# A change to a kernel

A Trainium2 kernel in raw Bass for eight cores. Each change is traced through the code before it is run; then its result is given, and at the end why.

## The inputs

From the reference program:

~~~python
D_MODEL = 1024
BATCH = 1
SEQ = 256
DEPTH = 2
N_A_LAYERS = DEPTH // 2
N_B_LAYERS = DEPTH - N_A_LAYERS
HG_HEADS = 8
HG_DK = D_MODEL // HG_HEADS
HG_DV = D_MODEL // HG_HEADS
HG_CHUNK = 32
SW_Q_HEADS = 16
SW_KV_HEADS = 4
SW_HEAD_DIM = D_MODEL // SW_Q_HEADS
SW_GROUP = SW_Q_HEADS // SW_KV_HEADS
SW_WINDOW = 128
ROPE_THETA = 500000.0
ROPE_DIMS = SW_HEAD_DIM // 4
PEER_HEADS = 8
PEER_NKEYS = 128
PEER_EXPERTS = PEER_NKEYS * PEER_NKEYS
PEER_QDIM = 256
PEER_HALF = PEER_QDIM // 2
PEER_TOPK = 16
PEER_TOKEN_BLOCK = 128
DN_ALPHA = (2.0 * DEPTH) ** 0.25
DN_BETA = (8.0 * DEPTH) ** -0.25
LN_EPS = 1e-5
RMS_EPS = 1e-6
kernel_name = "yoco_hgrn2_swa_sink_peer_deepnorm"
F32 = jnp.float32
_drawn_inputs = setup_inputs
def setup_inputs(seed: int = 0) -> dict:
    key = jax.random.key(seed)
    ks = jax.random.split(key, 20)
    D = D_MODEL
    HGW = HG_HEADS * HG_DK
    nrm = jax.random.normal
    x = nrm(ks[0], (BATCH, SEQ, D), F32)
    positions = (jnp.arange(SEQ, dtype=jnp.int32)[None, :]
                 + jax.random.randint(ks[1], (BATCH, 1), 0, SEQ, dtype=jnp.int32))
    col_scale = jnp.concatenate([jnp.ones((2 * HGW,), F32), DN_BETA * jnp.ones((HGW,), F32),
                                 jnp.ones((HGW,), F32)]) * (D ** -0.5)
    hg_w_in = nrm(ks[2], (N_A_LAYERS, D, 4 * HGW), F32) * col_scale
    hg_lb = 0.1 * nrm(ks[3], (N_A_LAYERS + 1, HGW), F32)
    hg_norm_w = 1.0 + 0.02 * nrm(ks[4], (N_A_LAYERS, HG_HEADS * HG_DV), F32)
    hg_w_o = nrm(ks[5], (N_A_LAYERS, HG_HEADS * HG_DV, D), F32) * ((HG_HEADS * HG_DV) ** -0.5) * DN_BETA
    sw_w_q = nrm(ks[6], (N_B_LAYERS, D, SW_Q_HEADS * SW_HEAD_DIM), F32) * (D ** -0.5)
    sw_sinks = 0.5 * nrm(ks[7], (N_B_LAYERS, SW_Q_HEADS), F32)
    sw_w_o = nrm(ks[8], (N_B_LAYERS, SW_Q_HEADS * SW_HEAD_DIM, D), F32) * ((SW_Q_HEADS * SW_HEAD_DIM) ** -0.5) * DN_BETA
    kvw = SW_KV_HEADS * SW_HEAD_DIM
    w_kv = jnp.concatenate([nrm(ks[9], (D, kvw), F32) * (D ** -0.5),
                            nrm(ks[10], (D, kvw), F32) * (D ** -0.5) * DN_BETA], axis=1)
    peer_w_q = nrm(ks[11], (DEPTH, D, PEER_HEADS * PEER_QDIM), F32) * (D ** -0.5)
    peer_sub_keys = nrm(ks[12], (DEPTH, PEER_HEADS, 2, PEER_NKEYS, PEER_HALF), F32) * (PEER_HALF ** -0.5)
    peer_u = nrm(ks[13], (DEPTH, PEER_EXPERTS, D), F32) * (D ** -0.5)
    peer_v = nrm(ks[14], (DEPTH, PEER_EXPERTS, D), F32) * DN_BETA
    ln_mix_g = 1.0 + 0.02 * nrm(ks[15], (DEPTH, D), F32)
    ln_mix_b = 0.02 * nrm(ks[16], (DEPTH, D), F32)
    ln_ffn_g = 1.0 + 0.02 * nrm(ks[17], (DEPTH, D), F32)
    ln_ffn_b = 0.02 * nrm(ks[18], (DEPTH, D), F32)
    return {"x": x, "positions": positions, "hg_w_in": hg_w_in, "hg_lb": hg_lb,
            "hg_norm_w": hg_norm_w, "hg_w_o": hg_w_o, "sw_w_q": sw_w_q, "sw_sinks": sw_sinks,
            "sw_w_o": sw_w_o, "w_kv": w_kv, "peer_w_q": peer_w_q, "peer_sub_keys": peer_sub_keys,
            "peer_u": peer_u, "peer_v": peer_v, "ln_mix_g": ln_mix_g, "ln_mix_b": ln_mix_b,
            "ln_ffn_g": ln_ffn_g, "ln_ffn_b": ln_ffn_b}
def setup_inputs(seed=0):
    import zlib
    import numpy as np
    out = dict(_drawn_inputs(seed))
    spreads = {}
    factors = {'hg_lb': 2.963, 'sw_sinks': 29.238}
    for name, (base, spread) in spreads.items():
        noise = np.random.default_rng([zlib.crc32(name.encode()), seed]).standard_normal(out[name].shape)
        drawn = base * np.exp(spread * noise) if base else spread * noise
        out[name] = __import__('jax').numpy.asarray(drawn.astype(out[name].dtype))
    for name, factor in factors.items():
        out[name] = (out[name] * factor).astype(out[name].dtype)
    return out
~~~

## The kernel

This version passes the check below. Parts that the changes do not touch are left out, as marked.

~~~python
from contextlib import ExitStack
import numpy as np
import concourse.bass as bass
from concourse import mybir
F32 = mybir.dt.float32
F32R = mybir.dt.float32r
I32 = mybir.dt.int32
U32 = mybir.dt.uint32
ALU = mybir.AluOpType
ACT = mybir.ActivationFunctionType
AX = mybir.AxisListType.X
P = 128
CORES = 8
D = 1024
SEQ = 256
OWN = SEQ // CORES
WIN = P + OWN
PAST = SEQ - WIN
DC = D // P
HEADS = 8
CHUNK = 32
NCH = SEQ // CHUNK
FIRST = PAST // CHUNK
CPB = P // CHUNK
PARTS = P // OWN
QUART = D // PARTS
QH = 16
KVH = 4
# ... lines 29 to 47 left out
PI_IN = 3.1415925
ROUND = 12582912.0
UNIT = 2048
RING = 8
XT_PARTS = 4
# ... lines 53 to 67 stand in the diff
LAST_PAIRS, GATES = 6, 12
class Chain:
    def __init__(self, eng, sem):
        self.eng, self.sem, self.n = eng, sem, 0
    def __call__(self, ins):
        self.n += 1
        ins.then_inc(self.sem, 1)
        self.eng.wait_ge(self.sem, self.n)
def build(nc, xT, x_a, x_b, positions, first_key, stream, keys, lb, norm_w, sinks, ln, ln_b, tables_u, tables_v,
          out):
    with ExitStack() as ctx:
        def sb(name, shape, dt=F32):
            return ctx.enter_context(nc.sbuf_tensor(name, shape, dt))
        def sem(name):
            return ctx.enter_context(nc.semaphore(name))
# ... lines 83 to 101 left out
        W = overlaid("ring", [("raw", [P, RING, UNIT], F32)], [("lo", [P, RING, UNIT], F32R)])
# ... lines 103 to 105 left out
        ident, iota = sb("ident", [P, P]), sb("iota", [P, WIN])
# ... lines 107 to 114 left out
        sink_t, norm_t = sb("sink_t", [P, KVH]), sb("norm_t", [P, HEADS])
# ... lines 116 to 118 left out
        B = overlaid(
            "main",
            [("xT_t", [P, DC, SEQ], F32), ("fT", [P, HEADS, SEQ], F32), ("kT", [P, HEADS, SEQ], F32),
             ("decT", [P, HEADS, SEQ], F32), ("qT", [P, HEADS, WIN], F32), ("gT", [P, HEADS, WIN], F32),
             ("v_row", [P, 2, D], F32),
             [[("w_hi", [P, HI_RING, UNIT], F32R), ("xT_hi", [P, DC, SEQ], F32R), ("xT_lo", [P, DC, SEQ], F32R)],
# ... lines 125 to 153 left out
        ps = ctx.enter_context(nc.psum_tensor("ps", [P, 8, 512], F32))
        def banks(b):
            return ps[:, b:b + 2, :].rearrange("p a b -> p (a b)")
        acc_a, acc_b, hps_a, hps_b = banks(0), ps[:, 4, :], banks(6), banks(2)
        acc_1, hps_1 = ps[:, 2, :], banks(0)
        w_in = [sem(f"w_in{i}") for i in range(RING)]
# ... lines 160 to 167 stand in the diff
        dve_own, pool_own = sem("dve_own"), sem("pool_own")
        consts, folds = sem("consts"), sem("folds")
# ... lines 170 to 177 stand in the diff
        par_b_in, b_stats, b_whole = sem("par_b_in"), sem("b_stats"), sem("b_whole")
        var_ready, rstd_ready, row_ready = sem("var_ready"), sem("rstd_ready"), sem("row_ready")
        h_turned, hT_ready, hA_ready, h_spread = (
            sem("h_turned"), sem("hT_ready"), sem("hA_ready"), sem("h_spread"))
        q_copied, sc_ready, sc_copied = sem("q_copied"), sem("sc_ready"), sem("sc_copied")
        mixed_a, q1st_done, q1st_copied, sc1st_ready, sc1st_copied = (
            sem("mixed_a"), sem("q1st_done"), sem("q1st_copied"), sem("sc1st_ready"), sem("sc1st_copied"))
        gate_in, gate_exp, expert_ready = sem("gate_in"), sem("gate_exp"), sem("expert_ready")
        dots, gelus, weights, v_used = sem("dots"), sem("gelus"), sem("weights"), sem("v_used")
        kva_done, kva_read, kvb_copied, kvb_done, kvb_read, aq_read = (
            sem("kva_done"), sem("kva_read"), sem("kvb_copied"), sem("kvb_done"), sem("kvb_read"),
            sem("aq_read"))
        roped, a_turned, a_read = sem("roped"), sem("a_turned"), sem("a_read")
        logits, shifted, exps, probs, p_turned, p_read, a_out, a_copied = (
            sem("logits"), sem("shifted"), sem("exps"), sem("probs"), sem("p_turned"), sem("p_read"),
            sem("a_out"), sem("a_copied"))
        q1_copied, q1_turned, stored = sem("q1_copied"), sem("q1_turned"), sem("stored")
        block = ctx.enter_context(nc.Block())
        def split_hi(act, n):
            u = SPLIT[n]
            act.wait_ge(w_in[u % RING], 16 * (u // RING + 1))
# ... lines 199 to 209 stand in the diff
        def _(sp):
            def load(u):
                if u >= RING:
                    sp.wait_ge(unit_done, u - RING + 1)
                sp.dma_start(ring[:, u % RING, :], stream[u]).then_inc(w_in[u % RING], 16)
# ... lines 215 to 220 left out
            for i in range(XT_PARTS):
                c = slice(i * DC // XT_PARTS, (i + 1) * DC // XT_PARTS)
                sp.dma_start(B.xT_t[:, c, :], xT[:, c, :]).then_inc(xT_in[i], 16)
# ... lines 224 to 232 left out
            sp.wait_ge(o_ready, HEADS // 2)
# ... lines 234 to 258 left out
        def _(pool):
# ... lines 260 to 274 left out
            m3 = B.ones[:].rearrange("p (c i) -> p c i", c=CPB)
            own(pool.affine_select(out=m3, in_=m3, compare_op=ALU.is_ge, fill=0.0, base=0,
                                   pattern=[[CHUNK, CPB], [1, CHUNK]], channel_multiplier=-1))
            own(pool.affine_select(out=m3, in_=m3, compare_op=ALU.is_ge, fill=0.0, base=0,
                                   pattern=[[-CHUNK, CPB], [0, CHUNK]], channel_multiplier=1))
            own(pool.tensor_copy(B.mask_att[:], B.ones[:]))
            own(pool.memset(B.mask_first[:], 1.0))
            own(pool.affine_select(out=B.mask_first[:], in_=B.mask_first[:], compare_op=ALU.is_equal,
                                   fill=0.0, base=0, pattern=[[1, CHUNK]], channel_multiplier=0))
# ... lines 284 to 291 stand in the diff
                    to[:, n % ROWS, :], None, table,
                    bass.IndirectOffsetOnAxis(ap=B.expert[:, u, k:k + 1], axis=0)).then_inc(
                    arrived[n % ROWS], 16)
            def gather_up(layer, g):
                u, first = divmod(g * GROUP, SLOTS)
                if first % TOPK == 0:
                    pool.wait_ge(expert_ready, 2 * u + first // TOPK + 1)
                for k in range(first, first + GROUP):
# ... lines 300 to 303 left out
            def gather_down(layer, g):
                u, first = divmod(g * GROUP, SLOTS)
# ... lines 306 to 317 left out
        def _(pe):
            def unit(u):
                pe.wait_ge(w_in[u % RING], 16 * (u // RING + 1))
                return ring[:, u % RING, :]
            def col_unit(u, dst, act):
                w = unit(u)
                for c in range(2):
                    for dc in range(DC):
                        last = pe.matmul(dst(c), w[:, (c * DC + dc) * P:(c * DC + dc + 1) * P], act[:, dc, :],
                                         start=(dc == 0), stop=(dc == DC - 1))
                last.then_inc(unit_done, 1)
            def row_unit(u, k, blocks, width=D, keep=False, done=None):
# ... lines 330 to 340 left out
                elif done is not None:
                    last.then_inc(done, 1)
            def two(bank, n):
                return lambda c: ps[:, bank, c * 256:c * 256 + n]
            pe.wait_ge(half_in, 16)
            for c in range(2):
                if c:
                    unit(U_F)
                for dc in range(DC):
                    if c == 0 and dc % (DC // XT_PARTS) == 0:
                        pe.wait_ge(xT_in[dc * XT_PARTS // DC], 16)
                    last = pe.matmul(two(0, SEQ)(c), ring[:, 0, (c * DC + dc) * P:(c * DC + dc + 1) * P],
                                     B.xT_t[:, dc, :], start=(dc == 0), stop=(dc == DC - 1))
            last.then_inc(unit_done, 1)
# ... lines 355 to 364 stand in the diff
                hi, lo = split_unit(U_F + k)
                for c in range(2):
                    for dc in range(DC):
                        f = slice((c * DC + dc) * P, (c * DC + dc + 1) * P)
                        for i, (w, x) in enumerate(((hi, B.xT_hi), (hi, B.xT_lo), (lo, B.xT_hi))):
                            last = pe.matmul(two(k, SEQ)(c), w[:, f], x[:, dc, :], start=(dc == 0 and i == 0),
                                             stop=(dc == DC - 1 and i == 2))
                last.then_inc(unit_done, 1)
            for k in range(4):
                pe.wait_ge(f_read, k + 1)
                col_unit(U_Q + k, two(k, WIN), B.xT_t[:, :, PAST:])
            for k in range(4):
                hi, lo = split_unit(U_I + k)
                for tb in range(2):
                    t = slice(tb * P, (tb + 1) * P)
                    for j in range(2):
                        dc = 2 * k + j
                        for i, (w, x) in enumerate(((hi, B.xT_hi), (lo, B.xT_hi), (hi, B.xT_lo))):
                            for half in range(2):
                                o = j * D + half * 512
                                last = pe.matmul(ps[:, 4 + 2 * tb + half, :], x[:, dc, t], w[:, o:o + 512],
# ... lines 386 to 393 stand in the diff
            for h in range(HEADS):
                last = pe.matmul(ps[P - CHUNK:, 6, h * CHUNK:(h + 1) * CHUNK], B.kT[:, h, PAST:P],
                                 B.qT[:, h, 0:CHUNK], start=True, stop=True)
            last.then_inc(att_raw, 1)
            for half in range(2):
                for b in range(4):
                    h = 4 * half + b
# ... lines 401 to 473 stand in the diff
                    dc = 2 * k + j
                    for q in range(PARTS):
                        last = pe.matmul(ps[q * OWN:(q + 1) * OWN, bank, 0:QUART], act(dc),
# ... lines 477 to 483 stand in the diff
                         mixed_a if k == 3 else None)
            for k in range(4):
                quarter_unit(U_O0 + k, k, 1, lambda dc: B.oT[:, dc, P:])
            def turn_a(bank, n):
                pe.wait_ge(row_ready, n)
                for b in range(DC):
                    last = pe.transpose(ps[:, bank + b // 4, b % 4 * P:(b % 4 + 1) * P],
                                        h_a[:, b * P:(b + 1) * P], ident[:])
# ... lines 492 to 511 left out
            def first_queries(k, cols, done):
# ... lines 513 to 518 left out
                last.then_inc(done, 1)
# ... lines 520 to 547 left out
            def add_row(u, k, acc):
# ... lines 549 to 551 left out
                first, end = k == 0 and u in (0, 4, 5), k == SLOTS - 1 and u in (3, 4, 5)
                row = B.v_rows[:, n % ROWS, :]
                if u < A_UNITS:
                    for half in range(2):
                        f = slice(half * 512, (half + 1) * 512)
                        last = pe.matmul(acc[:, f], B.weight[:, n % ROWS, :], row[:, f], start=first, stop=end,
                                         skip_group_check=True)
                else:
                    for j in range(PARTS):
                        last = pe.matmul(acc[j * OWN:(j + 1) * OWN, 0:QUART], B.weight[:, n % ROWS, 0:OWN],
                                         row[:, j * QUART:(j + 1) * QUART], start=first, stop=end,
                                         skip_group_check=True)
# ... lines 564 to 631 left out
            for kv in range(KVH):
                v = slice(KV + kv * HD, KV + (kv + 1) * HD)
                for odd in range(2):
                    o = ps[odd * HD:(odd + 1) * HD, 1, 2 * kv * OWN:2 * (kv + 1) * OWN]
                    def heads(p):
# ... lines 637 to 668 left out
        @block.scalar
        def _(act):
            def pair(bank, n):
                return ps[:, bank, :].rearrange("p (c t) -> p c t", c=2)[:, :, 0:n]
            for i in range(XT_PARTS):
# ... lines 674 to 687 stand in the diff
                if k < 3:
                    split_hi(act, 2 + k)
            split_hi(act, 5)
            act.wait_ge(unit_done, U_I + 4)
            for tb in range(2):
                act.activation(B.v_row[:, tb, :], banks(4 + 2 * tb), ACT.Copy).then_inc(v_read, 1)
            def copy_gates(k):
                act.wait_ge(unit_done, U_G + k + 1)
                act.activation(B.gT[:, 2 * k:2 * k + 2, :], pair(GATE_BANKS[k], WIN), ACT.Silu).then_inc(g_read, 1)
            copy_gates(0)
            act.wait_ge(angles, 1)
# ... lines 699 to 720 stand in the diff
                act.activation(rstd[0:n, blk:blk + 1], rinv[0:n, blk:blk + 1], ACT.Sqrt).then_inc(rstd_ready, 1)
            def copy_turned_a(n, bank):
                act.wait_ge(h_turned, n)
                act.activation(B.hT[:, :, 0:P], ps[:, bank:bank + 2, :].rearrange("p a (b t) -> p (a b) t", b=4),
                               ACT.Copy).then_inc(hT_ready, 1)
            def copy_turned_b(n, bank):
                act.wait_ge(h_turned, n)
                act.activation(B.hT[:, :, P:].rearrange("p (j b) t -> p b j t", b=2),
                               ps[:, bank, 0:DC * OWN].rearrange("p (b j t) -> p b j t", b=2, j=PARTS),
                               ACT.Copy).then_inc(hT_ready, 1)
            def copy_scores(n, bank, to):
                act.wait_ge(sc_ready, n)
                act.activation(B.sc[:, to].rearrange("p c k -> p (c k)"), ps[:, bank, :], ACT.Copy).then_inc(
                    sc_copied, 1)
            def exp_gates(u):
                act.wait_ge(gate_in, u + 1)
                act.activation(B.gate[:, u, :], B.gate[:, u, :], ACT.Exp).then_inc(gate_exp, 1)
            def copy_first(k):
                act.wait_ge(q1st_done, k + 1)
                act.activation(C.q_t[:, 2 * k:2 * k + 2, 0:P], pair(2 + k, P), ACT.Copy).then_inc(q1st_copied, 1)
                act.wait_ge(sc1st_ready, k + 1)
                act.activation(B.sc[:, 0, 2 * k:2 * k + 2, :].rearrange("p c k -> p (c k)"),
                               ps[:, 4, 2 * k * NKEYS:2 * (k + 1) * NKEYS], ACT.Copy).then_inc(sc1st_copied, 1)
            def copy_queries(k):
                act.wait_ge(unit_done, U_PQ0 + k + 1)
                act.activation(C.q_t[:, 2 * k:2 * k + 2, :], pair(2 + k % 2, WIN), ACT.Copy).then_inc(q_copied, 1)
# ... lines 747 to 753 left out
            act.activation(hps_a, h_a[:], ACT.Copy).then_inc(hA_ready, 1)
# ... lines 755 to 758 left out
            for k in range(2):
                act.wait_ge(unit_done, U_PQ0 + k + 1)
                act.activation(C.q_t[:, 2 * k:2 * k + 2, P:], pair(2 + k, OWN), ACT.Copy).then_inc(q_copied, 1)
            exp_gates(0)
            copy_queries(2)
            for g in range(5 * NG):
# ... lines 765 to 779 left out
                if g == A_UNITS * NG + 11:
                    act.wait_ge(kva_done, 1)
                    act.activation(B.kv_a[:], ps[:, 0, :], ACT.Copy).then_inc(kva_read, 1)
            def copy_keys(n, bank, width, at):
                act.wait_ge(a_turned, n)
                act.activation(B.kT2[0:HD, :, at:at + width],
                               ps[0:HD, bank, 0:KVH * width].rearrange("p (h t) -> p h t", h=KVH),
                               ACT.Copy).then_inc(a_read, 1)
# ... lines 788 to 791 left out
            act.activation(C.kv_sum[:], ps[:, 7, :], ACT.Copy).then_inc(kvb_copied, 1)
            act.wait_ge(unit_done, U_WQ + 4)
            act.activation(C.q_row[:], ps[:, 2, 0:QUART], ACT.Copy).then_inc(aq_read, 1)
            act.wait_ge(kvb_done, 1)
            act.activation(C.kv_b[0:OWN, :], ps[0:OWN, 5, :], ACT.Copy).then_inc(kvb_read, 1)
            act.wait_ge(a_turned, 2)
            act.activation(C.q4T[0:HD].rearrange("p k g t -> p g k t"),
                           ps[0:HD, 6, :].rearrange("p (g k t) -> p g k t", g=GRP, k=KVH),
                           ACT.Copy).then_inc(a_read, 1)
# ... lines 801 to 805 left out
            act.activation(B.sexp[:], B.sexp[:], ACT.Exp).then_inc(exps, 1)
            act.wait_ge(p_turned, 1)
            act.activation(C.pT_a[:].rearrange("p h t -> p (h t)"), ps[:, 6, :], ACT.Copy).then_inc(p_read, 1)
            act.activation(pT_b[0:OWN].rearrange("p h t -> p (h t)"), ps[0:OWN, 7, :], ACT.Copy).then_inc(p_read, 1)
            act.wait_ge(a_out, 1)
            act.activation(aoT[:].rearrange("p c t -> p (c t)"), ps[:, 1, 0:DC * OWN], ACT.Copy).then_inc(a_copied, 1)
# ... lines 812 to 814 left out
            act.activation(C.q1_row[:], ps[:, 5, :], ACT.Copy).then_inc(q1_copied, 1)
            act.wait_ge(q1_turned, 1)
            act.activation(q1_t[:].rearrange("p (j c) t -> p c j t", c=4),
                           ps[:, 6, :].rearrange("p (c j t) -> p c j t", c=4, j=PARTS),
                           ACT.Copy).then_inc(q_copied, 1)
# ... lines 820 to 824 left out
        @block.vector
        def _(dve):
            own = Chain(dve, dve_own)
            for i in range(XT_PARTS):
                c = slice(i * DC // XT_PARTS, (i + 1) * DC // XT_PARTS)
# ... lines 830 to 842 stand in the diff
            own(last)
            for ahead, dst in ((0.0, B.red), (0.25, B.ang)):
                own(dve.tensor_scalar(B.rnd[:], B.ang[:], 1.0 / TWO_PI, ahead, ALU.mult, ALU.add))
                own(dve.tensor_scalar(B.rnd[:], B.rnd[:], ROUND, None, ALU.add))
                own(dve.tensor_scalar(B.rnd[:], B.rnd[:], ROUND, None, ALU.subtract))
                own(dve.scalar_tensor_tensor(dst[:], B.rnd[:], -C1, B.ang[:], ALU.mult, ALU.add))
                own(dve.scalar_tensor_tensor(dst[:], B.rnd[:], -C2, dst[:], ALU.mult, ALU.add))
                own(dve.scalar_tensor_tensor(dst[:], B.rnd[:], -C3, dst[:], ALU.mult, ALU.add))
                own(dve.tensor_scalar(dst[:], dst[:], ahead * TWO_PI, PI_IN, ALU.add, ALU.min))
# ... lines 852 to 860 left out
            own(dve.tensor_reduce(row_t[:, 0:1], bias_part[:, 0:OWN], AX, ALU.add))
            own(dve.tensor_scalar(row_t[:, 1:2], row_t[:, 0:1], float(P), None, ALU.add))
            for c, share in enumerate((1.0, 0.5)):
                own(dve.tensor_scalar(away_t[:, c, 0:1], lane_t[:], first_t[:, 0:1], share, ALU.is_lt, ALU.mult))
                own(dve.tensor_tensor(away_t[:, c, 1:2], away_t[:, c, 0:1], lane_t[:], ALU.mult))
                own(dve.tensor_scalar(away_t[:, c, 0:1], away_t[:, c, 0:1], -1.0, 1.0, ALU.mult, ALU.add))
            own(dve.tensor_scalar(bias_att[:], iota[:], row_t[:, 0:1], MASKED, ALU.is_le, ALU.mult))
# ... lines 868 to 905 stand in the diff
                B.mask_att[P - CHUNK:, P - CHUNK:].unsqueeze(1).broadcast_to([CHUNK, HEADS, CHUNK]),
                ps[P - CHUNK:, 6, 0:HEADS * CHUNK].rearrange("p (h t) -> p h t", h=HEADS)).then_inc(att_ready, 1)
            for half in range(2):
                dve.wait_ge(att_raw, half + 2)
                dve.copy_predicated(
# ... lines 911 to 963 stand in the diff
                mean = whole[:, 0:1] if blk else mean_var[:, 0, 0:1]
                dve.reciprocal(i, v).then_inc(var_ready, 1)
                own(dve.scalar_tensor_tensor(a, a, mean, par[:, 0, :], ALU.subtract, ALU.mult))
                dve.wait_ge(rstd_ready, k + 1)
                own(dve.scalar_tensor_tensor(i, e, -0.5, e, ALU.mult, ALU.mult))
                own(dve.tensor_tensor(i, i, v, ALU.mult))
                own(dve.scalar_tensor_tensor(e, i, 1.5, e, ALU.add, ALU.mult))
                dve.scalar_tensor_tensor(h[:], a, e, par[:, 1, :], ALU.mult, ALU.add).then_inc(row_ready, 1)
# ... lines 972 to 980 left out
            def norm_b(k, n, bank):
# ... lines 982 to 986 left out
                dve.scalar_tensor_tensor(q, m, m, q, ALU.mult, ALU.add).then_inc(b_stats, 1)
# ... lines 988 to 1041 left out
            def top_experts(u, h0):
# ... lines 1043 to 1057 left out
                dve.scalar_tensor_tensor(B.expert[:, u, k], B.key_sel[:, 0, k], float(NKEYS),
                                         B.key_sel[:, 1, k], ALU.mult, ALU.add).then_inc(expert_ready, 1)
# ... lines 1060 to 1070 left out
            def dot_group(g, h):
                u, first = divmod(g * GROUP, SLOTS)
# ... lines 1073 to 1078 left out
            def weight_group(g):
                u, first = divmod(g * GROUP, SLOTS)
# ... lines 1081 to 1167 left out
def kernel(x, positions, hg_w_in, hg_lb, hg_norm_w, hg_w_o, sw_w_q, sw_sinks, sw_w_o, w_kv, peer_w_q,
# ... lines 1169 to 1191 left out
    for c in range(CORES):
        end = OWN * (c + 1)
# ... lines 1194 to 1217 left out
~~~

## The check

Each version is built for the chip and then run in the instruction-level simulator with its race detector on. The run must end, and the outputs must be finite and agree with the reference within bounds. A version can fail by a data race, a semaphore race, a deadlock, NaN or inf, wrong values, a read of memory that it has not written, or a refusal by the build. The simulator fills memory that was never written with NaN and refuses most reads of bytes that still belong to an earlier tile. The race detector takes semaphore waits and drains, with what follows from them, as order. Queue order serves between TensorE's matmuls and transposes, except in the row-tile case below; on another engine it does not order a compute instruction's write after an earlier compute instruction's read, whatever the distance. It also counts as data races, when nothing orders them, two engines on one PSUM bank and 32-partition quadrant, reads included; two matmuls from different row tiles of one tiling mode into one bank and quadrant; and two Pool instructions in which different Q7 cores both read or both write the same 16 partitions, the cores being counted from each operand's start partition. A wait on an engine's compute instruction covers its earlier compute instructions. Most reads of SBUF or PSUM bytes last written under another tensor's name are refused, padding included.

## Change 1, to the kernel above

~~~diff
--- before.py
+++ after.py
@@ -53,15 +53,18 @@
 U_F, U_Q, U_I, U_G, U_O0, U_PQ0, U_KV, U_WQ, U_O1, U_PQ1, N_UNITS = np.cumsum(
     [0, 4, 4, 4, 4, 4, 8, 2, 4, 4, 8]).tolist()
 SPLIT = (U_F + 2, U_F + 3, U_I, U_I + 1, U_I + 2, U_I + 3)
-SPLIT_DVE = 2
 HI_RING = 3
 SLOTS = 32
 GROUP = 2
 NG = SLOTS // GROUP
 UNITS = 6
 A_UNITS = 4
-GATE_BANKS = (3, 7, 6, 7)
-O_BANKS = (1, 4)
+GATE_BANKS = (0, 0, 3, 0)
+KL_BANKS = (1, 2, 3, 7)
+PAST_BANKS = (1, 2)
+DELTA_BANKS = ((3, 7, 6, 4), (5, 0, 1, 2))
+O_BANKS, LATE_BANK = (7, 6), 4
+TURN_BANKS, TURN_LATE = (2, 3), 1
 ROWS = 6
 MASK_UNIT = 4
 CHOICE = {2: ("keys", 0), 3: ("keys", 1), 5: ("pairs", 0), 6: ("pairs", 1), 8: ("experts", 0), 10: ("experts", 1)}
@@ -160,8 +163,8 @@
         u_in = [sem(f"u_in{i}") for i in range(ROWS)]
         v_in = [sem(f"v_in{i}") for i in range(ROWS)]
         unit_done = sem("unit_done")
-        xT_hi_set, xT_lo_set, w_hi_set, w_lo_dve, w_lo_pool = (
-            sem("xT_hi_set"), sem("xT_lo_set"), sem("w_hi_set"), sem("w_lo_dve"), sem("w_lo_pool"))
+        xT_hi_set, xT_lo_set, w_hi_set, w_lo_set = (
+            sem("xT_hi_set"), sem("xT_lo_set"), sem("w_hi_set"), sem("w_lo_set"))
         xT_in = [sem(f"xT_in{i}") for i in range(XT_PARTS)]
         half_in, rows_in, small_in, keys_in, par_in = (
             sem("half_in"), sem("rows_in"), sem("small_in"), sem("keys_in"), sem("par_in"))
@@ -170,8 +173,8 @@
         lb_shift, lb_exp, angles, tables = sem("lb_shift"), sem("lb_exp"), sem("angles"), sem("tables")
         f_read, q_read, v_read, g_read = sem("f_read"), sem("q_read"), sem("v_read"), sem("g_read")
         decays, kl_turned, kl_read = sem("decays"), sem("kl_turned"), sem("kl_read")
-        att_raw, att_ready, delta, state_ready = (
-            sem("att_raw"), sem("att_ready"), sem("delta"), sem("state_ready"))
+        att_raw, att_ready, past_sum, past_set, delta, state_ready = (
+            sem("att_raw"), sem("att_ready"), sem("past_sum"), sem("past_set"), sem("delta"), sem("state_ready"))
         o_sum, o_sq, o_ms, o_rt, o_scaled, o_turned, o_ready = (
             sem("o_sum"), sem("o_sq"), sem("o_ms"), sem("o_rt"), sem("o_scaled"), sem("o_turned"),
             sem("o_ready"))
@@ -199,11 +202,11 @@
             if n >= HI_RING:
                 act.wait_ge(unit_done, SPLIT[n - HI_RING] + 1)
             act.activation(B.w_hi[:, n % HI_RING, :], ring[:, u % RING, :], ACT.Copy).then_inc(w_hi_set, 1)
-        def split_lo(eng, n, done):
+        def split_lo(dve, n):
             w = ring[:, SPLIT[n] % RING, :]
-            eng.wait_ge(w_hi_set, n + 1)
-            eng.tensor_tensor(W.lo[:, SPLIT[n] % RING, :], w, B.w_hi[:, n % HI_RING, :].bitcast(F32), ALU.subtract).then_inc(
-                done, 1)
+            dve.wait_ge(w_hi_set, n + 1)
+            dve.tensor_tensor(W.lo[:, SPLIT[n] % RING, :], w, B.w_hi[:, n % HI_RING, :].bitcast(F32),
+                              ALU.subtract).then_inc(w_lo_set, 1)
         def part(u, k):
             return SLOTS * u + k
         @block.sync
@@ -284,8 +287,6 @@
             for k in range(HALF):
                 own(pool.memset(B.freq[:, k:k + 1], float(np.float32(THETA) ** np.float32(-2 * k / ROPE))))
             pool.memset(B.att[:], 0.0).then_inc(consts, 1)
-            for n in range(SPLIT_DVE, len(SPLIT)):
-                split_lo(pool, n, w_lo_pool)
             def rows(table, to, arrived, u, k):
                 n = part(u, k)
                 pool.indirect_dma_start(
@@ -355,10 +356,7 @@
             col_unit(U_F + 1, two(1, SEQ), B.xT_t)
             def split_unit(u):
                 n = SPLIT.index(u)
-                if n < SPLIT_DVE:
-                    pe.wait_ge(w_lo_dve, n + 1)
-                else:
-                    pe.wait_ge(w_lo_pool, n - SPLIT_DVE + 1)
+                pe.wait_ge(w_lo_set, n + 1)
                 return B.w_hi[:, n % HI_RING, :], W.lo[:, u % RING, :]
             pe.wait_ge(xT_lo_set, XT_PARTS)
             for k in range(2, 4):
@@ -386,8 +384,9 @@
                                                  start=(dc == 0 and i == 0), stop=(dc == DC - 1 and i == 2),
                                                  skip_group_check=True)
                 last.then_inc(unit_done, 1)
-            pe.wait_ge(q_read, 4)
-            col_unit(U_G, two(GATE_BANKS[0], WIN), B.xT_t[:, :, PAST:])
+            def gate_unit(k):
+                col_unit(U_G + k, two(GATE_BANKS[k], WIN), B.xT_t[:, :, PAST:])
+            gate_unit(0)
             pe.wait_ge(consts, 1)
             pe.wait_ge(v_read, 2)
             pe.wait_ge(decays, HEADS)
@@ -401,73 +400,85 @@
                     last = pe.matmul(ps[:, 4 + half, b * P:(b + 1) * P], B.kT[:, h, P:], B.qT[:, h, CHUNK:],
                                      start=True, stop=True)
                 last.then_inc(att_raw, 1)
-            pe.wait_ge(g_read, 1)
+            pe.wait_ge(q_read, 4)
             pe.wait_ge(decays, HEADS + 1)
-            for g in range(4):
+            for g, bank in enumerate(KL_BANKS):
                 tb, half = divmod(g, 2)
                 for b in range(4):
-                    last = pe.transpose(ps[:, g, b * P:(b + 1) * P],
+                    last = pe.transpose(ps[:, bank, b * P:(b + 1) * P],
                                         B.fT[:, 4 * half + b, tb * P:(tb + 1) * P], ident[:])
                 last.then_inc(kl_turned, 1)
-            def state_sum(c, n):
-                tb = c // CPB
-                r = slice(0, PAST) if n == 0 else slice(c % CPB * CHUNK, (c % CPB + 1) * CHUNK)
-                if n >= 2:
-                    pe.wait_ge(state_ready, n - 1)
-                for h in range(HEADS):
-                    f = slice(h * P, (h + 1) * P)
-                    last = pe.matmul(ps[:, 2 * (n % 2) + h // 4, h % 4 * P:(h % 4 + 1) * P],
-                                     B.kl_row[r, tb, f], B.v_row[r, tb, f], start=True, stop=True)
-                last.then_inc(delta, 1)
-            def gate_unit(k):
-                if k == 2:
-                    pe.wait_ge(att_ready, 1)
-                if k == 3:
-                    pe.wait_ge(g_read, 2)
-                col_unit(U_G + k, two(GATE_BANKS[k], WIN), B.xT_t[:, :, PAST:])
-            def from_state(c):
-                pe.wait_ge(state_ready, c + 1)
-                for h in range(HEADS):
-                    last = pe.matmul(ps[(c - 1) * CHUNK:c * CHUNK, 4 + h // 4, h % 4 * P:(h % 4 + 1) * P],
-                                     B.qT[:, h, c * CHUNK:(c + 1) * CHUNK], B.state[:, c, h * P:(h + 1) * P],
-                                     start=False, stop=(c == 4), skip_group_check=True)
-                    if c == 4 and h % 4 == 3:
-                        last.then_inc(o_sum, 1)
+            pe.wait_ge(g_read, 1)
+            gate_unit(1)
+            def chunk_sum(r, tb, half, bank, done):
+                for b in range(4):
+                    f = slice((4 * half + b) * P, (4 * half + b + 1) * P)
+                    last = pe.matmul(ps[:, bank, b * P:(b + 1) * P], B.kl_row[r, tb, f], B.v_row[r, tb, f],
+                                     start=True, stop=True)
+                last.then_inc(done, 1)
+            def chunk_sums(half):
+                for n, bank in enumerate(DELTA_BANKS[half]):
+                    c = FIRST + n
+                    chunk_sum(slice(c % CPB * CHUNK, (c % CPB + 1) * CHUNK), c // CPB, half, bank, delta)
+            pe.wait_ge(kl_read, 2)
+            for half in range(2):
+                chunk_sum(slice(0, PAST), 0, half, PAST_BANKS[half], past_sum)
             pe.wait_ge(kl_read, 4)
-            state_sum(0, 0)
-            state_sum(FIRST, 1)
+            pe.wait_ge(att_ready, 2)
+            chunk_sums(0)
             pe.wait_ge(att_ready, 3)
-            for h in range(HEADS):
-                pe.matmul(ps[:, 4 + h // 4, h % 4 * P:(h % 4 + 1) * P], B.att[:, h, CHUNK:],
-                          B.v_row[:, 1, h * P:(h + 1) * P], start=(h % 4 == 0), stop=False,
-                          skip_group_check=True)
-            state_sum(FIRST + 1, 2)
-            state_sum(FIRST + 2, 3)
-            from_state(1)
-            from_state(2)
-            state_sum(FIRST + 3, 4)
-            gate_unit(1)
-            from_state(3)
-            pe.wait_ge(state_ready, 4)
-            for h in range(HEADS):
-                f = slice(h * P, (h + 1) * P)
-                o = ps[P - CHUNK:, 2 + h // 4, h % 4 * P:(h % 4 + 1) * P]
-                pe.matmul(o, B.att[:, h, 0:CHUNK], B.v_row[:, 0, f], start=True, stop=False)
-                last = pe.matmul(o, B.qT[:, h, 0:CHUNK], B.state[:, 0, f], start=False, stop=True)
-            last.then_inc(o_sum, 1)
-            from_state(4)
+            pe.wait_ge(g_read, 2)
+            pe.wait_ge(past_set, 2)
+            chunk_sums(1)
+            pe.wait_ge(state_ready, 1)
             gate_unit(2)
-            gate_unit(3)
-            pe.wait_ge(o_scaled, 3)
-            for h in range(HEADS):
-                last = pe.transpose(ps[:, 0, h * CHUNK:(h + 1) * CHUNK],
-                                    B.o_row[P - CHUNK:, 0, h * P:(h + 1) * P], ident[P - CHUNK:, P - CHUNK:])
-            for half, bank in enumerate(O_BANKS):
+            def inside(half):
                 for b in range(4):
                     h = 4 * half + b
-                    last = pe.transpose(ps[:, bank, b * P:(b + 1) * P], B.o_row[:, 1, h * P:(h + 1) * P],
-                                        ident[:])
+                    pe.matmul(ps[:, O_BANKS[half], b * P:(b + 1) * P], B.att[:, h, CHUNK:],
+                              B.v_row[:, 1, h * P:(h + 1) * P], start=(b == 0), stop=False, skip_group_check=True)
+            def from_states(half):
+                pe.wait_ge(state_ready, 4 * half + 4)
+                for b in range(4):
+                    h = 4 * half + b
+                    for c in range(1, 5):
+                        last = pe.matmul(ps[(c - 1) * CHUNK:c * CHUNK, O_BANKS[half], b * P:(b + 1) * P],
+                                         B.qT[:, h, c * CHUNK:(c + 1) * CHUNK], B.state[:, c, h * P:(h + 1) * P],
+                                         start=False, stop=(b == 3), skip_group_check=True)
+                last.then_inc(o_sum, 1)
+            pe.wait_ge(state_ready, 3)
+            inside(0)
+            inside(1)
+            from_states(0)
+            for j in range(2):
+                for q in range(PARTS):
+                    h = 2 * q + j
+                    pe.matmul(ps[q * CHUNK:(q + 1) * CHUNK, LATE_BANK, j * P:(j + 1) * P], B.att[:, h, 0:CHUNK],
+                              B.v_row[:, 0, h * P:(h + 1) * P], start=True, stop=False, skip_group_check=True)
+                for q in range(PARTS):
+                    h = 2 * q + j
+                    last = pe.matmul(ps[q * CHUNK:(q + 1) * CHUNK, LATE_BANK, j * P:(j + 1) * P],
+                                     B.qT[:, h, 0:CHUNK], B.state[:, 0, h * P:(h + 1) * P], start=False, stop=True,
+                                     skip_group_check=True)
+            last.then_inc(o_sum, 1)
+            from_states(1)
+            gate_unit(3)
+            def turn_half(half):
+                pe.wait_ge(o_scaled, 2 * half + 1)
+                for b in range(4):
+                    h = 4 * half + b
+                    last = pe.transpose(ps[:, TURN_BANKS[half], b * P:(b + 1) * P],
+                                        B.o_row[:, 1, h * P:(h + 1) * P], ident[:])
                 last.then_inc(o_turned, 1)
+            turn_half(0)
+            pe.wait_ge(o_scaled, 2)
+            for h in range(HEADS):
+                r = slice(h // 2 * CHUNK, (h // 2 + 1) * CHUNK)
+                last = pe.transpose(ps[:, TURN_LATE, h * CHUNK:(h + 1) * CHUNK],
+                                    B.o_row[r, 0, h % 2 * P:(h % 2 + 1) * P], ident[r, r])
+            last.then_inc(o_turned, 1)
+            pe.wait_ge(g_read, 3)
+            turn_half(1)
             def quarter_unit(u, k, bank, act):
                 w = unit(u)
                 for j in range(2):
@@ -477,7 +488,6 @@
                                          w[:, j * D + q * QUART:j * D + (q + 1) * QUART], start=(dc == 0),
                                          stop=(dc == DC - 1), skip_group_check=True)
                 last.then_inc(unit_done, 1)
-            pe.wait_ge(g_read, 4)
             for k in range(4):
                 pe.wait_ge(o_ready, k + 1)
                 row_unit(U_O0 + k, k, [(lambda half: ps[:, 6 + half, :], lambda dc: B.oT[:, dc, 0:P])], D, True,
@@ -674,14 +684,13 @@
                 c = slice(i * DC // XT_PARTS, (i + 1) * DC // XT_PARTS)
                 act.wait_ge(xT_in[i], 16)
                 act.activation(B.xT_hi[:, c, :], B.xT_t[:, c, :], ACT.Copy).then_inc(xT_hi_set, 1)
+            act.wait_ge(lb_shift, 1)
+            act.activation(B.lb_t[:], B.lb_t[:], ACT.Exp).then_inc(lb_exp, 1)
+            split_hi(act, 0)
+            split_hi(act, 1)
             for k in range(4):
                 act.wait_ge(unit_done, U_F + k + 1)
                 act.activation(B.fT[:, 2 * k:2 * k + 2, :], pair(k, SEQ), ACT.Sigmoid).then_inc(f_read, 1)
-                if k == 0:
-                    split_hi(act, 0)
-                    split_hi(act, 1)
-            act.wait_ge(lb_shift, 1)
-            act.activation(B.lb_t[:], B.lb_t[:], ACT.Exp).then_inc(lb_exp, 1)
             for k in range(4):
                 act.wait_ge(unit_done, U_Q + k + 1)
                 act.activation(B.qT[:, 2 * k:2 * k + 2, :], pair(k, WIN), ACT.Silu).then_inc(q_read, 1)
@@ -699,22 +708,25 @@
             act.activation(sin_t[:], B.red[:], ACT.Sin).then_inc(tables, 1)
             act.wait_ge(angles, 2)
             act.activation(cos_t[:], B.ang[:], ACT.Sin).then_inc(tables, 1)
-            for g in range(4):
+            for g, bank in enumerate(KL_BANKS):
                 tb, half = divmod(g, 2)
                 act.wait_ge(kl_turned, g + 1)
-                act.activation(B.kl_row[:, tb, half * 512:(half + 1) * 512], ps[:, g, :],
+                act.activation(B.kl_row[:, tb, half * 512:(half + 1) * 512], ps[:, bank, :],
                                ACT.Copy).then_inc(kl_read, 1)
             copy_gates(1)
-            act.wait_ge(o_sum, 1)
-            act.activation(B.o_row[P - CHUNK:, 0, :], banks(2)[P - CHUNK:], ACT.Square).then_inc(o_sq, 1)
-            for half in range(2):
-                act.wait_ge(o_sum, half + 2)
-                act.activation(B.sq[:, half * 512:(half + 1) * 512], ps[:, 4 + half, :],
-                               ACT.Square).then_inc(o_sq, 1)
-            for n, f in enumerate((B.o_rms[P - CHUNK:, 0, :], B.o_rms[:, 1, 0:4], B.o_rms[:, 1, 4:8])):
+            for half, bank in enumerate(PAST_BANKS):
+                act.wait_ge(past_sum, half + 1)
+                act.activation(B.state[:, 0, half * 512:(half + 1) * 512], ps[:, bank, :], ACT.Copy).then_inc(
+                    past_set, 1)
+            copy_gates(2)
+            for n, (sq, o) in enumerate(((B.sq[:, 0:512], ps[:, O_BANKS[0], :]),
+                                         (B.o_row[:, 0, 0:2 * P], ps[:, LATE_BANK, 0:2 * P]),
+                                         (B.sq[:, 512:], ps[:, O_BANKS[1], :]))):
+                act.wait_ge(o_sum, n + 1)
+                act.activation(sq, o, ACT.Square).then_inc(o_sq, 1)
+            for n, f in enumerate((B.o_rms[:, 1, 0:4], B.o_rms[:, 0, 0:2], B.o_rms[:, 1, 4:8])):
                 act.wait_ge(o_ms, n + 1)
                 act.activation(f, f, ACT.Sqrt).then_inc(o_rt, 1)
-            copy_gates(2)
             copy_gates(3)
             def root(k, blk, n):
                 act.wait_ge(var_ready, k + 1)
@@ -830,13 +842,50 @@
                 dve.wait_ge(xT_hi_set, i + 1)
                 dve.tensor_tensor(B.xT_lo[:, c, :], B.xT_t[:, c, :], B.xT_hi[:, c, :].bitcast(F32),
                                   ALU.subtract).then_inc(xT_lo_set, 1)
-            for n in range(SPLIT_DVE):
-                split_lo(dve, n, w_lo_dve)
             dve.wait_ge(small_in, 16 * 5)
             own(dve.tensor_tensor(B.lb_m[:], B.lb_t[:, 0, :], B.lb_t[:, 1, :], ALU.max))
             dve.tensor_tensor(B.lb_t[:], B.lb_t[:], B.lb_m[:].unsqueeze(1).broadcast_to([P, 2, HEADS]),
                               ALU.subtract).then_inc(lb_shift, 1)
+            dve.wait_ge(lb_exp, 1)
+            own(dve.tensor_tensor(B.lb_m[:], B.lb_t[:, 0, :], B.lb_t[:, 1, :], ALU.add))
+            own(dve.reciprocal(B.lb_m[:], B.lb_m[:]))
+            dve.tensor_tensor(B.lb_1[:], B.lb_t[:, 1, :], B.lb_m[:], ALU.mult)
+            own(dve.tensor_tensor(B.lb_f[:], B.lb_t[:, 0, :], B.lb_m[:], ALU.mult))
+            split_lo(dve, 0)
+            split_lo(dve, 1)
             dve.wait_ge(consts, 1)
+            def chunks(ap):
+                return ap.rearrange("p (n s) -> p n s", s=CHUNK)
+            for k in range(4):
+                dve.wait_ge(f_read, k + 1)
+                for h in (2 * k, 2 * k + 1):
+                    last = dve.tensor_scalar(B.fT[:, h, :], B.fT[:, h, :], B.lb_1[:, h:h + 1], B.lb_f[:, h:h + 1],
+                                             ALU.mult, ALU.add)
+                own(last)
+                own(dve.tensor_scalar(B.kT[:, 2 * k:2 * k + 2, :], B.fT[:, 2 * k:2 * k + 2, :], -1.0, 1.0, ALU.mult,
+                                      ALU.add))
+                for h in (2 * k, 2 * k + 1):
+                    f, kt, dec = B.fT[:, h, :], B.kT[:, h, :], B.decT[:, h, :]
+                    own(dve.tensor_tensor(chunks(B.first[:]), chunks(f),
+                                          B.mask_first[:].unsqueeze(1).broadcast_to([P, NCH, CHUNK]), ALU.mult))
+                    own(dve.tensor_tensor_scan(dec, f, B.first[:], 0.0, ALU.mult, ALU.max))
+                    own(dve.reciprocal(B.tmp[:], dec))
+                    own(dve.tensor_tensor(kt, kt, B.tmp[:], ALU.mult))
+                    end = chunks(dec)[:, :, CHUNK - 1:CHUNK].broadcast_to([P, NCH, CHUNK])
+                    own(dve.tensor_tensor(chunks(f), chunks(kt), end, ALU.mult))
+                if k >= 2:
+                    split_lo(dve, 2 * k - 2)
+                    split_lo(dve, 2 * k - 1)
+            for h in range(HEADS):
+                if h % 2 == 0:
+                    dve.wait_ge(q_read, h // 2 + 1)
+                dve.tensor_tensor(B.qT[:, h, :], B.qT[:, h, :], B.decT[:, h, PAST:], ALU.mult).then_inc(decays, 1)
+            own(dve.tensor_tensor(B.past[:], B.decT[:, :, PAST - CHUNK - 1], B.decT[:, :, PAST - 1], ALU.mult))
+            past = B.fT[:, :, 0:CHUNK]
+            dve.tensor_tensor(past, past, B.past[:].unsqueeze(2).broadcast_to([P, HEADS, CHUNK]), ALU.mult)
+            past = B.fT[:, :, CHUNK:2 * CHUNK]
+            dve.tensor_tensor(past, past, B.decT[:, :, PAST - 1:PAST].broadcast_to([P, HEADS, CHUNK]),
+                              ALU.mult).then_inc(decays, 1)
             own(dve.tensor_copy(B.pos_f[:], B.pos_i[:]))
             for tb in range(2):
                 last = dve.tensor_scalar(B.ang[:, tb, :], B.freq[:], B.pos_f[:, tb:tb + 1], None, ALU.mult)
@@ -868,38 +917,6 @@
             for bound, op in ((row_t[:, 1:2], ALU.is_gt), (first_t[:, 0:1], ALU.is_lt)):
                 own(dve.tensor_scalar(bias_part[:], iota[:], bound, MASKED, op, ALU.mult))
                 own(dve.tensor_tensor(bias_att[:], bias_att[:], bias_part[:], ALU.min))
-            dve.wait_ge(lb_exp, 1)
-            own(dve.tensor_tensor(B.lb_m[:], B.lb_t[:, 0, :], B.lb_t[:, 1, :], ALU.add))
-            own(dve.reciprocal(B.lb_m[:], B.lb_m[:]))
-            dve.tensor_tensor(B.lb_1[:], B.lb_t[:, 1, :], B.lb_m[:], ALU.mult)
-            own(dve.tensor_tensor(B.lb_f[:], B.lb_t[:, 0, :], B.lb_m[:], ALU.mult))
-            dve.wait_ge(f_read, 4)
-            for h in range(HEADS):
-                last = dve.tensor_scalar(B.fT[:, h, :], B.fT[:, h, :], B.lb_1[:, h:h + 1], B.lb_f[:, h:h + 1],
-                                         ALU.mult, ALU.add)
-            own(last)
-            own(dve.tensor_scalar(B.kT[:], B.fT[:], -1.0, 1.0, ALU.mult, ALU.add))
-            def chunks(ap):
-                return ap.rearrange("p (n s) -> p n s", s=CHUNK)
-            for h in range(HEADS):
-                f, k, dec = B.fT[:, h, :], B.kT[:, h, :], B.decT[:, h, :]
-                own(dve.tensor_tensor(chunks(B.first[:]), chunks(f),
-                                      B.mask_first[:].unsqueeze(1).broadcast_to([P, NCH, CHUNK]), ALU.mult))
-                own(dve.tensor_tensor_scan(dec, f, B.first[:], 0.0, ALU.mult, ALU.max))
-                own(dve.reciprocal(B.tmp[:], dec))
-                own(dve.tensor_tensor(k, k, B.tmp[:], ALU.mult))
-                end = chunks(dec)[:, :, CHUNK - 1:CHUNK].broadcast_to([P, NCH, CHUNK])
-                dve.tensor_tensor(chunks(f), chunks(k), end, ALU.mult)
-                if h % 2 == 0:
-                    dve.wait_ge(q_read, h // 2 + 1)
-                dve.tensor_tensor(B.qT[:, h, :], B.qT[:, h, :], dec[:, PAST:], ALU.mult).then_inc(decays, 1)
-            own(dve.tensor_tensor(B.past[:], B.decT[:, :, PAST - CHUNK - 1], B.decT[:, :, PAST - 1], ALU.mult))
-            past = B.fT[:, :, 0:CHUNK]
-            dve.wait_ge(decays, HEADS)
-            dve.tensor_tensor(past, past, B.past[:].unsqueeze(2).broadcast_to([P, HEADS, CHUNK]), ALU.mult)
-            past = B.fT[:, :, CHUNK:2 * CHUNK]
-            dve.tensor_tensor(past, past, B.decT[:, :, PAST - 1:PAST].broadcast_to([P, HEADS, CHUNK]),
-                              ALU.mult).then_inc(decays, 1)
             dve.wait_ge(att_raw, 1)
             dve.copy_predicated(
                 B.att[P - CHUNK:, :, 0:CHUNK],
@@ -911,53 +928,54 @@
                     B.att[:, 4 * half:4 * half + 4, CHUNK:],
                     B.mask_att[:].unsqueeze(1).broadcast_to([P, 4, P]),
                     ps[:, 4 + half, :].rearrange("p (h t) -> p h t", h=4)).then_inc(att_ready, 1)
-            for n in range(5):
-                dve.wait_ge(delta, n + 1)
-                new = banks(2 * (n % 2))
-                if n == 0:
-                    dve.tensor_copy(B.state[:, 0, :], new).then_inc(state_ready, 1)
-                    continue
-                dve.wait_ge(state_ready, n)
-                end = PAST + n * CHUNK - 1
-                for h in range(HEADS):
-                    f = slice(h * P, (h + 1) * P)
-                    last = dve.scalar_tensor_tensor(B.state[:, n, f], B.state[:, n - 1, f],
-                                                    B.decT[:, h, end:end + 1], new[:, f], ALU.mult, ALU.add)
-                last.then_inc(state_ready, 1)
-            late = slice(P - CHUNK, P)
-            blocks = ((late, 0, slice(0, HEADS), B.o_row[late, 0, :], banks(2)[late]),
-                      (slice(0, P), 1, slice(0, 4), B.sq[:, 0:512], ps[:, 4, :]),
-                      (slice(0, P), 1, slice(4, 8), B.sq[:, 512:1024], ps[:, 5, :]))
-            for n, (r, tb, hs, sq, _) in enumerate(blocks):
-                ms = B.o_rms[r, tb, hs]
+            def normed_gates(k):
+                hs = slice(2 * k, 2 * k + 2)
+                dve.wait_ge(g_read, k + 1)
+                own(dve.tensor_tensor(B.gT[:, hs, :], B.gT[:, hs, :],
+                                      norm_t[:, hs].unsqueeze(2).broadcast_to([P, 2, WIN]), ALU.mult))
+            normed_gates(0)
+            normed_gates(1)
+            for half in range(2):
+                dve.wait_ge(past_set, half + 1)
+                for n in range(1, 5):
+                    dve.wait_ge(delta, 4 * half + n)
+                    if n > 1:
+                        dve.wait_ge(state_ready, 4 * half + n - 1)
+                    end = PAST + n * CHUNK - 1
+                    for b in range(4):
+                        h = 4 * half + b
+                        f = slice(h * P, (h + 1) * P)
+                        last = dve.scalar_tensor_tensor(
+                            B.state[:, n, f], B.state[:, n - 1, f], B.decT[:, h, end:end + 1],
+                            ps[:, DELTA_BANKS[half][n - 1], b * P:(b + 1) * P], ALU.mult, ALU.add)
+                    last.then_inc(state_ready, 1)
+            blocks = ((B.o_rms[:, 1, 0:4], B.sq[:, 0:512], B.o_row[:, 1, 0:512], ps[:, O_BANKS[0], :]),
+                      (B.o_rms[:, 0, 0:2], B.o_row[:, 0, 0:2 * P], B.o_row[:, 0, 0:2 * P],
+                       ps[:, LATE_BANK, 0:2 * P]),
+                      (B.o_rms[:, 1, 4:8], B.sq[:, 512:], B.o_row[:, 1, 512:], ps[:, O_BANKS[1], :]))
+            for n, (ms, sq, _, _) in enumerate(blocks):
                 dve.wait_ge(o_sq, n + 1)
                 own(dve.tensor_reduce(ms, sq.rearrange("p (h e) -> p h e", e=P), AX, ALU.add))
                 own(dve.tensor_scalar(ms, ms, 1.0 / P, RMS_EPS, ALU.mult, ALU.add))
                 dve.reciprocal(ms, ms).then_inc(o_ms, 1)
-            for n, (r, tb, hs, _, o) in enumerate(blocks):
-                heads = hs.stop - hs.start
+            for n, (ms, _, row, o) in enumerate(blocks):
+                heads = 2 if n == 1 else 4
                 dve.wait_ge(o_rt, n + 1)
-                dve.tensor_tensor(
-                    B.o_row[r, tb, hs.start * P:hs.stop * P].rearrange("p (h e) -> p h e", e=P),
-                    o.rearrange("p (h e) -> p h e", e=P),
-                    B.o_rms[r, tb, hs].unsqueeze(2).broadcast_to([r.stop - r.start, heads, P]),
-                    ALU.mult).then_inc(o_scaled, 1)
+                dve.tensor_tensor(row.rearrange("p (h e) -> p h e", e=P), o.rearrange("p (h e) -> p h e", e=P),
+                                  ms.unsqueeze(2).broadcast_to([P, heads, P]), ALU.mult).then_inc(o_scaled, 1)
+            normed_gates(2)
             for k in range(4):
                 hs = slice(2 * k, 2 * k + 2)
-                dve.wait_ge(g_read, k + 1)
-                last = dve.tensor_tensor(B.gT[:, hs, :], B.gT[:, hs, :],
-                                         norm_t[:, hs].unsqueeze(2).broadcast_to([P, 2, WIN]), ALU.mult)
-            own(last)
-            for k in range(4):
-                hs = slice(2 * k, 2 * k + 2)
-                dve.wait_ge(o_turned, k // 2 + 1)
+                if k == 3:
+                    normed_gates(3)
+                dve.wait_ge(o_turned, k // 2 + 2)
                 dve.tensor_tensor(
                     B.oT[:, hs, 0:CHUNK],
-                    ps[:, 0, 2 * k * CHUNK:2 * (k + 1) * CHUNK].rearrange("p (h t) -> p h t", h=2),
+                    ps[:, TURN_LATE, 2 * k * CHUNK:2 * (k + 1) * CHUNK].rearrange("p (h t) -> p h t", h=2),
                     B.gT[:, hs, 0:CHUNK], ALU.mult)
                 dve.tensor_tensor(
                     B.oT[:, hs, CHUNK:],
-                    ps[:, O_BANKS[k // 2], k % 2 * 2 * P:(k % 2 + 1) * 2 * P].rearrange("p (h t) -> p h t", h=2),
+                    ps[:, TURN_BANKS[k // 2], k % 2 * 2 * P:(k % 2 + 1) * 2 * P].rearrange("p (h t) -> p h t", h=2),
                     B.gT[:, hs, CHUNK:], ALU.mult).then_inc(o_ready, 1)
             def scale_rows(k, a, h, blk, par):
                 v, e, i = var_eps[:, blk:blk + 1], rstd[:, blk:blk + 1], rinv[:, blk:blk + 1]
~~~

### Trace

1. Hunks, in order.
- Constants: `SPLIT_DVE` goes; `GATE_BANKS`, `KL_BANKS`, `PAST_BANKS`, `DELTA_BANKS`, `O_BANKS`, `LATE_BANK`, `TURN_BANKS` and `TURN_LATE` reassign PSUM banks.
- Semaphores: `w_lo_dve`/`w_lo_pool` merge into `w_lo_set`; `past_sum` and `past_set` are new.
- `split_lo` runs on DVE only; the Pool loop goes.
- PE: `split_unit` wait; `gate_unit(0)` without its `q_read` wait; transposes into banks 1,2,3,7; chunk sums per half; late rows packed as four heads down the quadrants by two across in bank 4; new turns into banks 2, 1, 3; `g_read, 4` wait removed.
- ACT: Exp and the first two splits move earlier; past state copied by ACT; squares reordered.
- DVE: decay work moved up, past state and norms rearranged.

2. Can the split chain deadlock? PE needs `w_lo_set` 1 and 2 for U_F+2 and U_F+3. ACT runs `split_hi` 0 and 1 before any `f_read`, after `lb_shift`, which DVE gives after the xT parts and `small_in`. DVE does `split_lo` 0 and 1 before waiting `f_read`. At k=2 DVE waits `w_hi_set` 3 and 4; ACT gives these after Q copies 0 and 1, whose units need `f_read` 1 and 2, already given by ACT. At k=3 it waits 5 and 6; the sixth needs `unit_done` of U_I+0, which needs `w_lo_set` 3, set at k=2. The chain advances.

3. Is bank 0 free at `gate_unit(0)`? It held Q unit 0, read at `q_read` 1. PE has passed `w_lo_set` 6, which follows `w_hi_set` 6, and ACT issues that after all four Q copies; a wait on an engine's compute instruction covers its earlier compute instructions. Ordered.

4. DVE decays. `lb_1` has no increment, but the `own` on `lb_f` after it covers it. Each of `first`, `decT`, `tmp`, `kT`, `fT` goes through `own`. `decays` reaches 8 after the qT products and 9 after the past scaling; PE waits 8 before `att_raw` and 9 before the fT transposes. `mask_first` is covered by the `consts` wait before the loop.

5. Transposes into `KL_BANKS`. Banks 1, 2, 3 held Q (`q_read, 4` waited) and bank 7 held a v bank (`v_read, 2` waited). ACT copies each after `kl_turned`. `gate_unit(1)` into bank 0 waits `g_read, 1`. These close.

6. Past sums: banks 1 and 2 were read at `kl_read` 1 and 2, and `kl_read, 2` is waited. Rows 0 to 96 of tb 0 lie in groups 0 and 1 only, so kl_row is ready.

7. `chunk_sums(0)` into 3, 7, 6, 4: `kl_read, 4` frees 3 and 7; `att_ready, 2` frees 6 and 4. `chunk_sums(1)` into 5, 0, 1, 2: `att_ready, 3`, `g_read, 2`, `past_set, 2`. The operands are 32 rows: c=3 at rows 96, c=4 at 0, c=5 at 32, c=6 at 64. These are four row tiles, but each writes its own bank, so no bank sees two of them unsynchronised.

8. State counts. DVE waits `past_set` half+1, then `delta` 4·half+n for n=1..4. `state_ready` runs 1..8. `normed_gates(1)` before it needs `g_read` 2, which ACT gives before the past copies, and PE's `gate_unit(1)` depends on neither state nor delta. No cycle.

9. Bank reuse afterwards. `gate_unit(2)` in bank 3: `state_ready, 1`. `inside` in banks 7 and 6: `state_ready, 3` covers n=2 and n=3. Late in bank 4: `from_states(0)` waited 4. `gate_unit(3)` in bank 0: `from_states(1)` waited 8.
In banks 7 and 6 only b=0 starts; b=1..3 find clear bits, overwrite, and `from_states` adds with start=False. In bank 4 the j=0 groups end before the j=1 start clears the bits of that quadrant. Sums come out right; these matmuls contract all 128 rows and differ only in column tiles.

10. Norm chain: `o_sum` 1, 2, 3 are half 0, late, half 1, the order of ACT's squares and DVE's `blocks`. Late squares go into `o_row[:, 0, 0:256]`, are reduced with `own`, and then overwritten after `o_rt`. ACT writes all those rows first. Consistent.

11. `turn_half(0)` in bank 2 is covered by `state_ready` 8, bank 3 by `g_read, 3`, bank 1 by `state_ready` 8. What do the late turns do within bank 1?
`r = slice(h // 2 * CHUNK, (h // 2 + 1) * CHUNK)`
`last = pe.transpose(ps[:, TURN_LATE, h * CHUNK:(h + 1) * CHUNK], B.o_row[r, 0, ...], ident[r, r])`
h=0,1: input partitions 0..31, output all 128 partitions of bank 1, columns 0..63. h=2,3: partitions 32..63, columns 64..127. h=6,7: partitions 96..127, columns 192..255.
Each contracts 32 rows, and the row tile comes from the SBUF start partition: 0, 32, 64, 96. All four quadrants of bank 1 are therefore written from four different row tiles of the same 32-row by 128-column mode.

12. Does anything order h=1 before h=2? The loop has no wait; only the last transpose increments `o_turned`. PE queue order does not serve across row tiles. The Trainium skill's page "PSUM — Partial Sum Buffer" says different row tiles may not access one bank at the same time, that software must synchronise them, and that disjoint columns do not help within one bank and quadrant. Its TensorE page defines a transpose as a MATMUL in transpose mode, so the rule reaches these instructions. The removed version took all eight heads from `P - CHUNK:`, one row tile, so the hazard is new.

13. Remaining: `o_turned` is 1, 2, 3; DVE waits 2 for k=0,1 and 3 for k=2,3, matching. `normed_gates(3)` needs `g_read` 4, which ACT gives after `o_rt` 3, before any need. The removed `g_read, 4` is implied by `o_ready, 4` for bank 0. Banks 6 and 7 for U_O0 are free after `o_scaled, 3`. The overlay lines are left out, so lifetimes there are not judged.

14. Weighing: no deadlock, stale read or wrong sum appears. The late turns put unordered row tiles into bank 1 on every run, and the check names that case as a data race. Values in the simulator would probably be right, so the detector should be what stops this version.

Verdict before the run: it fails with a data race (chance of passing: 6 in 100).

### Result

The version failed with a data race.

~~~text
PsumBankConflict: PSUM bank conflict (core 0): PE WRITE(ps) and the earlier PE WRITE(ps) both use PSUM bank 1, partitions 0-31, and nothing orders them: the earlier instruction is PE instruction #486 and engine PE is only synchronized with PE instructions through #464. PSUM collision: two Tensor Engine matmuls from different row tiles (stationary operands at SBUF partitions 0 and 32, tiling mode 32x128) write the same PSUM bank quadrant (partitions 0-127 and 0-127) without ordering. The PE array runs different row tiles of one tiling mode concurrently; on trn2 this is NRT error 1004 (PSUM_COLLISION) at 4 or more fp32 columns per matmul and silently wrong sums at 1-2 columns.
Prior Instruction I-2277 :  PE Matmult out=[dt.float32@ps_set+544:[[4096, 128], [1, 32]]] in=[dt.float32@ident_set:[[128, 32], [1, 32]], dt.float32@o_row_set+128:[[2048, 32], [1, 128]]] start_tensor_calc=True stop_tensor_calc=True is_transpose=True tile_size=(32, 128) tile_position=(0, 0) 
Current Instruction I-2278 :  PE Matmult out=[dt.float32@ps_set+576:[[4096, 128], [1, 32]]] in=[dt.float32@ident_set+4128:[[128, 32], [1, 32]], dt.float32@o_row_set+65536:[[2048, 32], [1, 128]]] start_tensor_calc=True stop_tensor_calc=True is_transpose=True tile_size=(32, 128) tile_position=(32, 0) 
~~~

## Trying a fix

Steps 11 and 12 found it: I-2277 is h=1 (column 32, partitions 0-31) and I-2278 is h=2 (column 64, partitions 32-63), both in bank 1 in mode 32x128. A repair needs one row tile: two full 128-row transposes, with DVE's columns re-indexed.

~~~diff
--- before.py
+++ after.py
@@ -473,8 +473,7 @@
             turn_half(0)
             pe.wait_ge(o_scaled, 2)
-            for h in range(HEADS):
-                r = slice(h // 2 * CHUNK, (h // 2 + 1) * CHUNK)
-                last = pe.transpose(ps[:, TURN_LATE, h * CHUNK:(h + 1) * CHUNK],
-                                    B.o_row[r, 0, h % 2 * P:(h % 2 + 1) * P], ident[r, r])
+            for j in range(2):
+                last = pe.transpose(ps[:, TURN_LATE, j * P:(j + 1) * P],
+                                    B.o_row[:, 0, j * P:(j + 1) * P], ident[:])
             last.then_inc(o_turned, 1)
             pe.wait_ge(g_read, 3)
@@ -972,5 +971,5 @@
                 dve.tensor_tensor(
                     B.oT[:, hs, 0:CHUNK],
-                    ps[:, TURN_LATE, 2 * k * CHUNK:2 * (k + 1) * CHUNK].rearrange("p (h t) -> p h t", h=2),
+                    ps[:, TURN_LATE, 0:2 * P].rearrange("p (h c) -> p h c", h=2)[:, :, k * CHUNK:(k + 1) * CHUNK],
                     B.gT[:, hs, 0:CHUNK], ALU.mult)
                 dve.tensor_tensor(
~~~

Both late transposes contract all 128 rows, so no two row tiles meet in bank 1. Head 2k+j sits at rows 32k and columns 128j of the packed rows, so its turn lands at column 128j+32k, which is what DVE now reads. All 128 rows are written before `o_scaled` 2, and no count changes. The risk is a second fault that the first hid, above all in the overlay lines left out or in the later bank handovers. Chance of passing: 80 in 100.

The patched version passed the check.

The pass confirms that the late turns clash no more and that DVE's re-indexed columns fit them; the patched version was not run on a chip. The patch cures the fault without a wait: both turns share one row tile. A repair did not strictly need that: a wait between turns of different row tiles, or a free bank for each row tile, would also have kept them apart. It gives up the eight 32-row turns and nothing else of the change. The two hunks were run together, so neither is proven alone. The run also showed no second fault, the risk that the forecast named.

## Why change 1 failed

Row tiles of one tiling mode can run at the same time, as the message says, and the check's text does not let queue order serve between them. It names the bank and quadrant, not the columns, and the two reported turns do write disjoint columns. Before the change every late turn started at `P - CHUNK`, in one row tile. A chip would be harmed too: the Trainium skill's page "PSUM — Partial Sum Buffer" gives error 1004 at four or more fp32 columns, and each failing turn has 32.

The trace in hindsight. The trace's verdict was right. Steps 11 and 12 decided it and hold: the four input partition ranges, the shared bank 1, and the question whether anything orders h=1 before h=2.

Recounted: columns 0..63 for h=0,1, 64..127 for h=2,3 and 192..255 for h=6,7; state counts 1 to 8; chunk rows 96, 0, 32, 64.

The patched version keeps the printed bank schedule, split chain and norm chain outside the two repaired places, so its pass settles those doubts for the simulator. Step 13 left overlay lifetimes open because the lines are left out; the pass settles them for the simulator too.

To carry over. When a change puts TensorE matmuls or transposes in different row tiles of one tiling mode, as 32-row slices at different start partitions are, check that no two from different row tiles write the same PSUM bank and quadrant with nothing but queue order between them, even at disjoint columns.
